# A change to a kernel

A Trainium2 kernel in Tile. Each change is traced through the code before it is run; then its result is given, and at the end why.

## The inputs

From the reference program:

~~~python
D_MODEL = 2048
BATCH = 1
SEQ = 256
DEPTH = 1
ATTN_WIDTH = D_MODEL // 2
CONV_WIDTH = D_MODEL - ATTN_WIDTH
HEAD_DIM = 128
N_HEADS = ATTN_WIDTH // HEAD_DIM
IN_COLS = 3 * ATTN_WIDTH + 2 * CONV_WIDTH
BLOCK = 256
TOP_BLOCKS = 3
Q_CHUNK = 16
CONV_K = 31
N_BUCKETS = 32
MAX_DISTANCE = 128
N_GROUPS = 4
EXPERTS_PER_GROUP = 8
N_EXPERTS = N_GROUPS * EXPERTS_PER_GROUP
EXPERT_TOP_K = 2
D_EXPERT = 256
PLE_DIM = 256
ALPHA = (2 * DEPTH) ** 0.25
BETA = (8 * DEPTH) ** -0.25
LN_EPS = 1e-5
kernel_name = "hymba_moba_conformer_hmoe_deepnorm"
_drawn_inputs = setup_inputs
def setup_inputs(seed: int = 0) -> dict:
    key = jax.random.key(seed)
    ks = jax.random.split(key, 24)
    f32 = jnp.float32
    nrm = lambda k, shape, s: jax.random.normal(k, shape, f32) * s
    return {
        "x": nrm(ks[0], (BATCH, SEQ, D_MODEL), 1.0),
        "p": nrm(ks[1], (DEPTH, BATCH, SEQ, PLE_DIM), 1.0),
        "w_in": nrm(ks[2], (DEPTH, D_MODEL, IN_COLS), D_MODEL ** -0.5),
        "conv_w": nrm(ks[3], (DEPTH, CONV_K, CONV_WIDTH), CONV_K ** -0.5),
        "conv_b": nrm(ks[4], (DEPTH, CONV_WIDTH), 0.02),
        "conv_ln_g": 1.0 + nrm(ks[5], (DEPTH, CONV_WIDTH), 0.02),
        "conv_ln_b": nrm(ks[6], (DEPTH, CONV_WIDTH), 0.02),
        "w_out": nrm(ks[7], (DEPTH, ATTN_WIDTH + CONV_WIDTH, D_MODEL), BETA * D_MODEL ** -0.5),
        "rel_bias": nrm(ks[8], (N_BUCKETS, N_HEADS), 0.5),
        "ln1_g": 1.0 + nrm(ks[9], (DEPTH, D_MODEL), 0.02),
        "ln1_b": nrm(ks[10], (DEPTH, D_MODEL), 0.02),
        "router_g_w": nrm(ks[11], (DEPTH, D_MODEL, N_GROUPS), D_MODEL ** -0.5),
        "router_g_b": nrm(ks[12], (DEPTH, N_GROUPS), 0.01),
        "router_e_w": nrm(ks[13], (DEPTH, D_MODEL, N_EXPERTS), D_MODEL ** -0.5),
        "router_e_b": nrm(ks[14], (DEPTH, N_EXPERTS), 0.01),
        "expert_w_gu": nrm(ks[15], (DEPTH, N_EXPERTS, D_MODEL, 2 * D_EXPERT), D_MODEL ** -0.5),
        "expert_w_down": nrm(ks[16], (DEPTH, N_EXPERTS, D_EXPERT, D_MODEL), BETA * D_EXPERT ** -0.5),
        "ln2_g": 1.0 + nrm(ks[17], (DEPTH, D_MODEL), 0.02),
        "ln2_b": nrm(ks[18], (DEPTH, D_MODEL), 0.02),
        "ple_w": nrm(ks[19], (DEPTH, PLE_DIM, D_MODEL), 0.5 * PLE_DIM ** -0.5),
        "ple_gate_w": nrm(ks[20], (DEPTH, D_MODEL, D_MODEL), D_MODEL ** -0.5),
    }
def setup_inputs(seed=0):
    import zlib
    import numpy as np
    out = dict(_drawn_inputs(seed))
    spreads = {}
    factors = {'conv_b': 3.532,
     'conv_ln_g': 6.003,
     'conv_ln_b': 5.896,
     'router_g_b': 6.491,
     'router_e_b': 5.383,
     'ln2_g': 2.909,
     'ln2_b': 2.928}
    for name, (base, spread) in spreads.items():
        noise = np.random.default_rng([zlib.crc32(name.encode()), seed]).standard_normal(out[name].shape)
        drawn = base * np.exp(spread * noise) if base else spread * noise
        out[name] = __import__('jax').numpy.asarray(drawn.astype(out[name].dtype))
    for name, factor in factors.items():
        out[name] = (out[name] * factor).astype(out[name].dtype)
    return out
~~~

## The kernel

This version passes the check below. Parts that the changes do not touch are left out, as marked.

~~~python
from contextlib import ExitStack, contextmanager
from itertools import product
import numpy as np
import concourse.bass as bass
import concourse.tile as tile
from concourse import mybir
from concourse._compat import with_exitstack
F32 = mybir.dt.float32
F32R = mybir.dt.float32r
I32 = mybir.dt.int32
AF = mybir.ActivationFunctionType
ALU = mybir.AluOpType
AX = mybir.AxisListType
SP = mybir.EngineType.SP
P = 128
T = 256
NT = 2
D = 2048
KT = D // P
# ... lines 20 to 22 left out
NE = 32
EPG = 8
NG = 4
CH = 512
NCH = D // CH
NB = 32
EPS = 1e-5
ALPHA = 2.0 ** 0.25
# ... lines 31 to 37 stand in the diff
AFF_LATE = 300
WOUT = ((0, (0, 1)), (1, (0, 1)), (2, (0, 1)), (0, (2, 3)), (1, (2, 3)), (2, (2, 3)), (3, (0, 1, 2, 3)))
TAPS = 1.6
STEPS = 2.5
XS = 1
DENSE_EVERY = 4
GS = (2, 2)
XTB = 8
TMB = 3
OSB = 4
WARM = (0, 20)
SCB = 3
UB = 6
PTB = 1
WSB = 3
def _t5_bucket(n):
    n = np.maximum(n, 0)
# ... lines 55 to 59 left out
def _constants():
    cols, where = [], {}
    def put(name, a):
# ... lines 63 to 65 left out
        cols.append(full)
# ... lines 67 to 93 left out
_SMALLS = (("convw", CT * CONV_K), ("convb", CT), ("clng", CT), ("clnb", CT), ("relb", NH),
           ("rw", KT * 36), ("rb", 36), ("g1c", KT), ("b1c", KT), ("g2c", KT), ("b2c", KT), ("pT", 2 * T))
# ... lines 96 to 103 left out
def tile_trunk(ctx, tc, xT, x, smalls, consts, win_m, win_v, wout, lnrows,
               gu, dn, plew, wgate, out):
    nc = tc.nc
    PE, ACT, DVE, POOL = nc.tensor, nc.scalar, nc.vector, nc.gpsimd
    @contextmanager
    def later(off):
        p = tc.cur_priority
        tc.cur_priority = p + off
        yield
        tc.cur_priority = p
    base = ctx.enter_context(tc.tile_pool(name="base", bufs=1))
    ringp = ctx.enter_context(tc.tile_pool(name="ring", bufs=RING))
    ps = ctx.enter_context(tc.tile_pool(name="ps", bufs=1, space=bass.MemoryType.PSUM))
    dram = ctx.enter_context(tc.tile_pool(name="dram", bufs=1, space=bass.MemoryType.DRAM))
    wsp = ctx.enter_context(tc.tile_pool(name="ws", bufs=WSB))
    rp = ctx.enter_context(tc.tile_pool(name="rp", bufs=1, side="right"))
    NC1 = _CE
    cst = base.tile([P, NC1], F32, name="cst")
# ... lines 122 to 129 stand in the diff
    def C(name):
        o, n = _CW[name]
        return cst[:, o:o + n] if o < NC1 else cst2[:, o - NC1:o - NC1 + n]
    def S_(name):
        o, n = _SW[name]
# ... lines 135 to 142 stand in the diff
        ACT.copy(h, src)
        return DVE.tensor_tensor(l, src, h.bitcast(F32), op=ALU.subtract)
    taps = []
    due, turn = [0.0], [0]
    rate = [TAPS]
    def step():
        turn[0] = 1 - turn[0]
        i = turn[0] if len(taps) > 1 else 0
        if next(taps[i], taps) is taps:
            taps.pop(i)
    def fill(ins):
        due[0] = min(due[0] + rate[0], 4 * rate[0]) if taps else 0.0
        with tc.issue_after(ins.ins):
# ... lines 156 to 158 left out
    def wsplit(src, name):
        h = wsp.tile([P, CH], F32R, tag="wh", name=f"{name}h")
        l = wsp.tile([P, CH], F32R, tag="wl", name=f"{name}l")
        fill(split(src, h, l))
        return h, l
    @contextmanager
    def in_order():
        traced = nc.cur_bb.bb.instructions
        mark = traced[-1]
        yield
# ... lines 169 to 178 left out
    def tok(t):
        return slice(t * P, (t + 1) * P)
    def mm_tok(outs, xh_, xl_, wh, wl, first, last):
        for t, o in enumerate(outs):
            PE.matmul(o, xh_(t), wh, start=first, stop=False)
            PE.matmul(o, xl_(t), wh, start=False, stop=False)
        for t, o in enumerate(outs):
            PE.matmul(o, xh_(t), wl, start=False, stop=last)
    def mm_last(outs, xh_, xl_, items):
        for t, o in enumerate(outs):
            for i, (kt, wh, wl) in enumerate(items):
                PE.matmul(o, xh_(kt, t), wh, start=False, stop=False)
                PE.matmul(o, xl_(kt, t), wh, start=False, stop=False)
                PE.matmul(o, xh_(kt, t), wl, start=False, stop=i == len(items) - 1)
    def warm(n, name):
        if n:
            o = pst([P, CH], f"warm{name}", "x")
            for _ in range(n):
                PE.matmul(o[:, :P], C("ident"), C("ident"), start=True, stop=True)
    def rstd_of(var, r, tmp, n):
        ACT.activation(r, var, AF.Sqrt, bias=epsc, scale=1.0)
        DVE.tensor_scalar(tmp, var, EPS, None, op0=ALU.add)
        DVE.reciprocal(r, r)
        if n is None:
            DVE.tensor_tensor(tmp, tmp, r, op=ALU.mult)
            DVE.tensor_tensor(tmp, tmp, r, op=ALU.mult)
        else:
            for t in range(n):
                c = slice(t, t + 1)
                DVE.scalar_tensor_tensor(tmp[:, c], r[:, c], r[:, c], tmp[:, c], op0=ALU.mult, op1=ALU.mult)
        DVE.tensor_scalar(tmp, tmp, -0.5, 1.5, op0=ALU.mult, op1=ALU.add)
        DVE.tensor_tensor(r, r, tmp, op=ALU.mult)
    wa0 = ringp.tile([P, D], F32, tag="ring", name="wa0")
    wg0 = ringp.tile([P, D], F32, tag="ring", name="wg0")
    xstage = [ringp.tile([P, D], F32, tag="ring", name=f"xT{i}") for i in range(2)]
    for q in range(4):
        qs, hs = slice(q * CH, (q + 1) * CH), slice(q % 2 * 1024, (q % 2 + 1) * 1024)
        nc.sync.dma_start(wa0[:, qs], win_m[24, :, qs])
        nc.sync.dma_start(xstage[q // 2][:, hs], xT[q // 2, :, hs])
        nc.sync.dma_start(wg0[:, qs], win_m[32, :, qs])
    xh = [ap.tile([P, 8, T], F32R, name=f"xh{i}") for i in range(2)]
    xl = [ap.tile([P, 8, T], F32R, name=f"xl{i}") for i in range(2)]
    def x_split(q):
        i = q // 2
        for k in range(q % 2 * 4, q % 2 * 4 + 4, XS):
            ks = slice(k, k + XS)
# ... lines 225 to 232 stand in the diff
            before(hf)
        for k in range(4):
            kt = hf * 4 + k
            a, b = X(kt)
            PE.matmul(o, wh[:, k * P:(k + 1) * P], a, start=kt == 0, stop=False)
            PE.matmul(o, wh[:, k * P:(k + 1) * P], b, start=False, stop=False)
        for k in range(4):
            kt = hf * 4 + k
            PE.matmul(o, wl[:, k * P:(k + 1) * P], X(kt)[0], start=False, stop=kt == KT - 1)
    def projT(m, name, between=(), w=None):
        w = w or load(win_m[m], f"w{name}")
# ... lines 244 to 267 left out
    def running(total, each, c):
        if c == 1:
            yield DVE.tensor_tensor(total, each[0], each[1], op=ALU.add)
        elif c > 1:
            yield DVE.tensor_tensor(total, total, each[c], op=ALU.add)
    for c in range(CT):
# ... lines 274 to 276 left out
        else:
# ... lines 278 to 281 left out
            wa1 = load(win_m[25], "wa1")
# ... lines 283 to 290 left out
        def convolve(c, u, y):
            for k in range(1, CONV_K):
                yield DVE.scalar_tensor_tensor(y, u[:, k:k + T], cw[:, c, k:k + 1], y, op0=ALU.mult, op1=ALU.add)
            yield from running(ysum, [yall[:, i] for i in range(CT)], c)
        taps.append(convolve(c, u, y))
# ... lines 296 to 301 left out
    for c in range(2):
        o = [pst([P, CH], f"pv{c}{t}", "g") for t in range(NT)]
        for g in range(4):
            w = load(win_v[c, g], f"wv{c}{g}")
            for k in range(4):
                kt = g * 4 + k
                wh, wl = wsplit(w[:, k * CH:(k + 1) * CH], f"wsv{c}{kt}")
                a, b = X(kt)
                mm_tok(o, lambda t: a[:, tok(t)], lambda t: b[:, tok(t)], wh, wl, kt == 0, kt == KT - 1)
        for t in range(NT):
            ACT.copy(v[t][:, c * CH:(c + 1) * CH], o[t])
    def conv_norm():
# ... lines 314 to 316 left out
        for c in range(CT):
            yield DVE.tensor_tensor(yall[:, c], yall[:, c], mean, op=ALU.subtract)
            ACT.activation(sq[c], yall[:, c], AF.Square)
            yield from running(ysum, sq, c)
# ... lines 321 to 324 left out
        with tc.issue_after(last_exp[0].ins):
            rstd_of(cvar, crs, ctmp, None)
        yield
        for c in range(CT):
            yield DVE.tensor_tensor(yall[:, c], yall[:, c], crs, op=ALU.mult)
            cs = ap.tile([P, T], F32, tag="sg", bufs=2, name=f"cs{c}")
            with tc.issue_after(last_exp[0].ins):
                last_swish[:] = [
                    ACT.activation(cs, yall[:, c], AF.Silu, bias=S_("clnb")[:, c:c + 1], scale=S_("clng")[:, c:c + 1])]
            yield split(cs, mixh[NH + c], mixl[NH + c])
    last_exp = []
    class Head:
# ... lines 337 to 363 left out
        def values(self):
            h = self.h
            av = pst([P, CH], f"av{h}", "d")[:, :T]
            hs = slice(h * P, (h + 1) * P)
            PE.matmul(av, v[0][:, hs], self.pt[:, 0:T], start=True, stop=False)
            PE.matmul(av[:, P:], v[1][:, hs], self.pt[:, T:], start=False, stop=True)
            split(av, mixh[h], mixl[h])
# ... lines 371 to 388 left out
    def after(first, then):
        for g in first:
            yield from g
        yield from then
# ... lines 393 to 403 left out
    def router_setup():
        nc.sync.dma_start(rw, smalls[:, _SE:_SE + _RN])
        for i, rows in enumerate((lng, lnb)):
            for c in range(NCH):
                nc.sync.dma_start(rows[c], lnrows[i:i + 1, c * CH:(c + 1) * CH].to_broadcast([P, CH]))
                scaled = ACT.mul(rows[c], rows[c], ALPHA)
        with tc.issue_after(scaled.ins):
            ACT.activation(dum, epsc, AF.Sqrt)
        rw3 = R_("rw").rearrange("p (k n) -> p k n", k=KT)
        gW = rw3
        bW = bp.tile([P, KT, 36], F32, name="bW")
        DVE.tensor_tensor(bW, rw3, R_("b1c").unsqueeze(2).to_broadcast([P, KT, 36]), op=ALU.mult)
        DVE.tensor_tensor(gW, rw3, R_("g1c").unsqueeze(2).to_broadcast([P, KT, 36]), op=ALU.mult)
# ... lines 417 to 426 left out
    outs, kept, held = {}, [], []
    for c, gs in WOUT:
        if c not in outs:
            outs[c] = [pst([P, CH], f"po{c}{t}", "d" if c == 2 else "g") for t in range(NT)]
        for g in gs:
            if g == 2:
                drain()
            w = load(wout[c, g], f"wo{c}{g}")
            for k in range(4):
                kt = g * 4 + k
                wh, wl = wsplit(w[:, k * CH:(k + 1) * CH], f"wso{c}{kt}")
                if c == 3 and kt >= KT - WSB:
                    held.append((kt, wh, wl))
                else:
                    mm_tok(outs[c], lambda t: mixh[kt][:, tok(t)], lambda t: mixl[kt][:, tok(t)], wh, wl,
                           kt == 0, kt == KT - 1)
        if held:
            mm_last(outs[c], lambda kt, t: mixh[kt][:, tok(t)], lambda kt, t: mixl[kt][:, tok(t)], held)
        if gs[-1] < 3:
            continue
        if c == 0:
            stA.close()
            sp = stS.enter_context(tc.tile_pool(name="sp", bufs=1))
            bp = stB.enter_context(tc.tile_pool(name="bp", bufs=1))
            rw = bp.tile([P, _RN], F32, name="rw")
            lng = [sp.tile([P, CH], F32, tag="Yh", bufs=4, name=f"lng{c}") for c in range(NCH)]
# ... lines 453 to 458 stand in the diff
            stats(z[t], st1[t], c)
        zT = [sp.tile([P, 2, T], F32, tag="XT", bufs=XTB, name=f"zT{c}{j}") for j in range(2)]
        for j in range(2):
            tp = pst([P, 2, T], f"zp{c}{j}", "x")
            for k, t in product(range(2), range(NT)):
                kt = c * 4 + 2 * j + k
                PE.transpose(tp[:, k, tok(t)], z[t][:, kt * P:(kt + 1) * P], C("ident"))
            (DVE.tensor_copy if c == 3 and j == 1 else ACT.copy)(zT[j], tp)
        kept.append((c, zT))
        if c < 2:
            continue
        if c == 2:
            lgp = [pst([P, CH], f"lgp{t}", "d")[:, :36] for t in range(NT)]
        for t, (c, zT), k in product(range(NT), kept, range(4)):
# ... lines 473 to 480 stand in the diff
            DVE.bn_aggr(mv[:, t], sts[t])
        r = pool.tile([P, NT], F32, name=f"r{name}")
        tmp = pool.tile([P, NT], F32, name=f"rt{name}")
        rstd_of(mv[:, :, 1], r, tmp, NT)
# ... lines 485 to 499 stand in the diff
            ACT.activation(z[t][:, cs], z[t][:, cs], AF.Identity, bias=mvr[t][2], scale=mvr[t][1])
    def turned(c, norm):
        tps_ = []
        for j in range(2):
            tp = pst([P, 2, T], f"tr{norm}{c}{j}", "x")
            for k in range(2):
                kt = c * 4 + j * 2 + k
                for t in range(NT):
                    PE.transpose(tp[:, k, t * P:(t + 1) * P], z[t][:, kt * P:(kt + 1) * P], C("ident"))
            tps_.append(tp)
        return tps_
    def hidden(c, tps_, pool, tag, bufs, norm):
        tmps = []
        for j, tp in enumerate(tps_):
            tmp = pool.tile([P, 2, T], F32, tag=tag, bufs=bufs, name=f"tm{norm}{c}{j}")
            for k in range(2):
                kt = c * 4 + j * 2 + k
                g_, b_ = (gbc[:, 2 * norm + i, kt:kt + 1] for i in range(2))
                if j:
                    DVE.tensor_scalar(tmp[:, k], tp[:, k], g_, b_, op0=ALU.mult, op1=ALU.add)
                else:
                    ACT.activation(tmp[:, k], tp[:, k], AF.Identity, bias=b_, scale=g_)
# ... lines 522 to 532 stand in the diff
            DVE.tensor_tensor(z[t][:, cs], z[t][:, cs], lng[c], op=ALU.mult)
            DVE.tensor_tensor(z[t][:, cs], z[t][:, cs], lnb[c], op=ALU.add)
    order = rp.tile([1, NE], I32, name="order")
    comb = rp.tile([P, NT, NE], F32, name="comb")
    def sources(src):
        kind, i = src
        if kind == "static":
            gs = [gu[i, g] for g in range(4)]
            ds_ = [dn[i, k] for k in range(2)]
        else:
            e = nc.values_load(order[0:1, i:i + 1], engines=[SP], min_val=0, max_val=NE - 1,
                               skip_runtime_bounds_check_because="an expert's index from a permutation")
            gs = [gu[bass.ds(e, 1), g].rearrange("o p f -> (o p) f") for g in range(4)]
            ds_ = [dn[bass.ds(e, 1), k].rearrange("o p f -> (o p) f") for k in range(2)]
        return f"{kind[0]}{i}", gs, ds_
    def down_at(k, n):
        o = k * 1024 + n % 2 * CH
        return slice(o, o + CH)
    last_silu = []
    def activate(nat, w, name):
        at = rp.tile([P, T], F32, tag="at", bufs=2, name=f"at{name}")
        last_silu[:] = [ACT.activation(at, nat[:, :T], AF.Silu)]
        DVE.scalar_tensor_tensor(at, at, w, nat[:, T:], op0=ALU.mult, op1=ALU.mult)
        return at
    class Dense:
        def __init__(self, src, cw_):
            self.cw_ = cw_
# ... lines 560 to 567 stand in the diff
            if kt // 4 not in self.gp:
                self.fetch(kt // 4)
            k = kt % 4
            self.ws[kt] = wsplit(self.gp[kt // 4][:, k * CH:(k + 1) * CH], f"wsg{self.name}{kt}")
        def mm(self, kt):
# ... lines 573 to 582 stand in the diff
                    self.prep(kt)
# ... lines 584 to 589 stand in the diff
            ah = rp.tile([P, 2, T], F32R, tag="dah", name=f"dah{name}")
            al = rp.tile([P, 2, T], F32R, tag="dal", name=f"dal{name}")
            for t in range(NT):
                at = activate(self.F[t], self.cw_(t), f"{name}{t}")
                tp = pst([P, 2, P], f"dtp{name}{t}", "x")
                for k in range(2):
                    PE.transpose(tp[:, k], at[:, k * P:(k + 1) * P], C("ident"))
                split(tp, ah[:, :, t * P:(t + 1) * P], al[:, :, t * P:(t + 1) * P])
            if not hasattr(self, "dp"):
                self.fetch_down()
            dp = self.dp
            for n in range(NCH):
                cs = slice(n * CH, (n + 1) * CH)
                o = [pst([P, CH], f"do{name}{n}{t}", "g") for t in range(NT)]
                for k in range(2):
                    wh, wl = wsplit(dp[n // 2][:, down_at(k, n)], f"wsd{name}{n}{k}")
                    mm_tok(o, lambda t: ah[:, k, tok(t)], lambda t: al[:, k, tok(t)], wh, wl, k == 0, k == 1)
                for t in range(NT):
                    DVE.tensor_tensor(z[t][:, cs], z[t][:, cs], o[t], op=ALU.add)
                if n == 1:
# ... lines 610 to 617 stand in the diff
    perm = bp.tile([NE, NE], F32, name="perm")
    sc = rp.tile([P, 2, NT, NE], F32, name="sc")
    poss = sc[:, 0]
    combs = sc[:, 1]
    def selection():
        G_ = lg[:, :, 0:NG]
        E_ = lg[:, :, NG:]
        off = rt("off", 36)
# ... lines 626 to 673 left out
    def places(pg_, rr, ka, kx, Aas):
# ... lines 675 to 687 left out
        last = DVE.tensor_tensor(comb, comb, cmb2, op=ALU.add)
        tps = pst([P, CH], "tps", "d")
        for t in range(NT):
            PE.transpose(tps[:NE, t * P:(t + 1) * P], pm[:, t], C("ident"))
            PE.transpose(tps[:NE, T + t * P:T + (t + 1) * P], comb[:, t], C("ident"))
        tsb = bp.tile([NE, 2 * T], F32, name="tsb")
        ACT.copy(tsb, tps[:NE])
        srt = pst([P, 2, NT, NE], "srt", "d")
        for i in range(2):
            for t in range(NT):
# ... lines 698 to 704 stand in the diff
            W = P + 64 if G == 4 else P
            io = C("iota1")[:, :M].unsqueeze(1).to_broadcast([P, G, M])
            Sw = sp.tile([P, NT, P], F32, tag="Sw", name=f"Sw{name}{b}")
            for t in range(NT):
                DVE.tensor_tensor(
                    S[:, t, b, :P].rearrange("p (g m) -> p g m", g=G), io,
                    poss[:, t, r0:r0 + G].unsqueeze(2).to_broadcast([P, G, M]), op=ALU.is_equal)
                if G == 4:
                    DVE.tensor_copy(S[:, t, b, P:W], S[:, t, b, :W - P].bitcast(F32))
                DVE.tensor_tensor(
                    Sw[:, t].rearrange("p (g m) -> p g m", g=G),
                    S[:, t, b, :P].bitcast(F32).rearrange("p (g m) -> p g m", g=G),
                    combs[:, t, r0:r0 + G].unsqueeze(2).to_broadcast([P, G, M]), op=ALU.mult)
            wp = pst([P, 2], f"wp{name}{b}", "x")
            for t in range(NT):
                PE.matmul(wp[:, 0:1], Sw[:, t], C("ones")[:, 0:1], start=t == 0, stop=t == 1)
            w = sp.tile([P, 1], F32, tag="w", bufs=4, name=f"w{name}{b}")
            ACT.copy(w, wp[:, 0:1])
            info.append((r0, M, w, S, f"{name}{b}"))
        yield
        for q in range(8):
            xp = pst([P, 2, T], f"xp{name}{q}", "x")
# ... lines 727 to 737 stand in the diff
            ACT.activation(xs[:, 0], xp[:, 0], AF.Identity, bias=gbc[:, 1, kt:kt + 1], scale=gbc[:, 0, kt:kt + 1])
            kt += 1
            DVE.tensor_scalar(xs[:, 1], xp[:, 1], gbc[:, 0, kt:kt + 1], gbc[:, 1, kt:kt + 1],
                              op0=ALU.mult, op1=ALU.add)
            XT.append(xs)
# ... lines 743 to 749 stand in the diff
    odi, dmi, *picked = selection()
    with tc.issue_after(odi.ins), tc.issue_after(dmi.ins):
# ... lines 752 to 759 stand in the diff
    cp = stC.enter_context(tc.tile_pool(name="cp", bufs=1))
# ... lines 761 to 769 stand in the diff
        G = P // M
        st = {128: None, 64: "st64", 32: "st32"}[M]
        srcs = [sources(("rank", r0 + e)) for e in range(G)]
        folds = []
        for e in range(G):
            _, gs, _ = srcs[e]
            s0 = b * P + e * M
            pg = pst([P, CH], f"pg{name}{e}", "g")
            for g in range(4):
                gp = load(gs[g], f"gu{name}{e}{g}")
                for k in range(4):
                    kt = g * 4 + k
                    j = kt % G
                    PE.matmul(pg[j * M:(j + 1) * M], XT[kt // 2][:, kt % 2, s0:s0 + M],
                              gp[:, k * CH:(k + 1) * CH],
                              start=kt < G, stop=kt >= KT - G, tile_position=(0, j * M) if G > 1 else None)
                yield
            if G > 1:
                pgs = cp.tile([P, CH], F32, tag="pgs", bufs=4, name=f"pgs{name}{e}")
                ACT.copy(pgs, pg)
                folds.append(pgs)
# ... lines 791 to 797 left out
        at = activate(nat, w, name)
# ... lines 799 to 804 left out
        for n in range(2 if G == 4 else 1):
            tp = pst([P, CH], f"stp{name}{n}", "x")[:, :T]
            for t in range(NT):
                PE.transpose(tp[:, t * P:(t + 1) * P], S[:, t, b, n * 64:n * 64 + P].bitcast(F32), C("ident"))
            sct = cp.tile([P, T], F32R, tag="sct", bufs=SCB, name=f"sct{name}{n}")
            ACT.copy(sct, tp)
            tabs.append(sct)
# ... lines 812 to 814 left out
        for hf in range(2):
            ns = (2 * hf, 2 * hf + 1)
            closing = done and hf == 1
            if closing:
                for n, t in product(ns, range(NT)):
# ... lines 820 to 822 left out
            Yh = {n: sp.tile([P, CH], F32R, tag="Yh", bufs=4, name=f"Yh{name}{n}") for n in ns}
            Yl = {n: sp.tile([P, CH], F32R, tag="Yl", bufs=4, name=f"Yl{name}{n}") for n in ns}
            for e0 in range(0, G, two):
# ... lines 826 to 828 left out
                for e in es:
                    src = srcs[e][2][hf]
                    if final:
                        dp[e] = ringp.tile([P, D], F32, tag="ring", name=f"dn{name}{e}{hf}")
                        v, sv = (a.rearrange("p (k f) -> p k f", k=2) for a in (dp[e], src))
                        for n in range(2):
                            cs = slice(n * CH, (n + 1) * CH)
                            nc.sync.dma_start(v[:, :, cs], sv[:, :, cs])
                    else:
                        dp[e] = load(src, f"dn{name}{e}{hf}")
# ... lines 839 to 845 left out
                for e in es:
                    yield
            if closing:
                with in_order():
                    for n in ns:
                        split(dps[n], Yh[n], Yl[n])
                        sct = tabs[n % 2 if G == 4 else 0]
                        for t in range(NT):
                            PE.matmul(sums[t, n], sct[:, tok(t)], Yh[n], start=False, stop=False)
                        for t in range(NT):
                            PE.matmul(sums[t, n], sct[:, tok(t)], Yl[n], start=False, stop=True)
                    for n, t in product(ns, range(NT)):
# ... lines 858 to 860 left out
            for n in ns:
                split(dps[n], Yh[n], Yl[n])
            for n in ns:
                for t in range(NT):
                    o = pst([P, CH], f"so{name}{n}{t}", "x")
                    ts_ = slice(t * P, (t + 1) * P)
                    sct = tabs[n % 2 if G == 4 else 0]
                    with tc.issue_after(mmi.ins):
                        PE.matmul(o, sct[:, ts_], Yh[n], start=True, stop=False)
                        PE.matmul(o, sct[:, ts_], Yl[n], start=False, stop=True)
                    zs = z[t][:, n * CH:(n + 1) * CH]
                    DVE.tensor_tensor(zs, zs, o, op=ALU.add)
                    if done:
                        done(t, n)
    st2 = [rp.tile([P, NCH, 6], F32, name=f"st2{t}") for t in range(NT)]
    def done(t, c):
# ... lines 877 to 883 stand in the diff
        pT = pool.tile([P, 2, T], F32, name="pT")
        o_ = _SW["pT"][0]
        nc.sync.dma_start(pT, smalls[:, o_:o_ + 2 * T].rearrange("p (k t) -> p k t", k=2))
        pw = [load(plew[k], f"pw{k}") for k in range(2)]
        ple.extend(pool.tile([P, D], F32, name=f"ple{t}") for t in range(NT))
        yield
        for c in range(NCH):
            cs = slice(c * CH, (c + 1) * CH)
            for t in range(NT):
                pl = pst([P, CH], f"pl{c}{t}", "g")
                for k in range(2):
                    PE.matmul(pl, pT[:, k, t * P:(t + 1) * P], pw[k][:, cs], start=k == 0, stop=k == 1)
                ACT.copy(ple[t][:, cs], pl)
            yield
    nxt, coming = [first], [iter(())]
    for i, (b0, b1, side) in enumerate(PAIRS):
        info, XT = nxt[0]
        def ahead():
            if i + 1 < len(PAIRS):
                info, XT = [], []
                nxt[0] = info, XT
                coming[0] = gather_steps(PAIRS[i + 1][:2], f"p{i + 1}", info, XT)
        def gathering(n):
            for _ in range(n):
                next(coming[0], None)
        last = done if i == len(PAIRS) - 1 else None
        if last:
            stH.close()
            gp_ = ctx.enter_context(tc.tile_pool(name="gp", bufs=1, side="right"))
            sd = embedding(gp_)
        s0 = block(info[0], XT, 0, ahead if b0[1] == 32 else None, last if b0[1] == 32 else None)
        s1 = block(info[1], XT, 1, None if b0[1] == 32 else ahead, None if b0[1] == 32 else last)
        if not last:
            sd = dense(side) if side is not None else iter(())
        if b0[1] == 32:
            m = 0
            for n in range(16):
                next(s0)
                m += 1
                for _ in range((n + 1) * 6 // 16 - n * 6 // 16):
                    next(s1)
                    m += 1
                if m >= DENSE_EVERY:
                    m -= DENSE_EVERY
                    next(sd, None)
            for _ in s1:
                pass
            for _ in s0:
                gathering(GS[0])
                m += 1
                if m >= DENSE_EVERY:
                    m -= DENSE_EVERY
                    next(sd, None)
        else:
            n = 0
            for st_ in (s0, s1):
                for _ in st_:
                    gathering(GS[1])
                    n += 1
                    if n % 4 == 2:
                        next(sd, None)
        for _ in sd:
            pass
        gathering(9)
    stC.close()
    stS.close()
    dp_ = ctx.enter_context(tc.tile_pool(name="dp", bufs=1))
    wgp = {g: load(wgate[0, g], f"wg0{g}") for g in (2, 3, 0, 1)}
    g2 = gp_.tile([P, D], F32, name="g2")
    b2 = dp_.tile([P, D], F32, name="b2")
# ... lines 954 to 961 stand in the diff
        ACT.activation(z[0][:, ps_], src[0], AF.Identity, bias=mvr[0][2], scale=mvr[0][1])
        DVE.tensor_scalar(z[1][:, ps_], src[1], mvr[1][0], mvr[1][1], op0=ALU.subtract, op1=ALU.mult)
    def turned2(p):
        tp = pst([P, 2, T], f"trH{p}", "x")
        for k, t in product(range(2), range(NT)):
            kt = 2 * p + k
            PE.transpose(tp[:, k, tok(t)], z[t][:, kt * P:(kt + 1) * P], C("ident"))
        return tp
    def hidden2(p, i, tp):
        tmp = dp_.tile([P, 2, T], F32, tag="tmH", bufs=TMB, name=f"tmH{p}")
        for k in range(2):
            kt = 2 * p + k
            g_, b_ = (gbc[:, 2 + j, kt:kt + 1] for j in range(2))
            if i % 2:
# ... lines 976 to 982 stand in the diff
        gates[kt] = h, l
    def gate_prep(kt):
        if kt not in gates:
            gate_high(kt)
        h, l = gates[kt]
# ... lines 988 to 994 stand in the diff
    pairs = (4, 5, 6, 7, 0, 1, 2, 3)
    order2 = [2 * p + k for p in pairs for k in range(2)]
    NP = len(pairs)
    with in_order():
        for kt in order2[:3]:
            gate_high(kt)
        mvr = norm_stats(st2, dp_, "n2")
        normed(pairs[0])
        normed(pairs[1])
        kt0 = order2[0]
        gate_prep(kt0)
        tps_ = []
        for k in range(2):
            tp = pst([P, T], f"trF{k}", "x")
            for t in range(NT):
                PE.transpose(tp[:, tok(t)], z[t][:, (kt0 + k) * P:(kt0 + k + 1) * P], C("ident"))
            tps_.append(tp)
        tmp = dp_.tile([P, 2, T], F32, tag="tmH", bufs=TMB, name="tmHF")
        ga, ba, gb_, bb = (gbc[:, 2 + j, kt0 + k:kt0 + k + 1] for k in range(2) for j in range(2))
# ... lines 1014 to 1020 stand in the diff
        for i in range(NP):
            gate_mm(order2[2 * i])
            if i == 0:
                turns[1] = turned2(pairs[1])
            if i + 1 < NP:
                hidden2(pairs[i + 1], i + 1, turns.pop(i + 1))
                gate_prep(order2[2 * i + 2])
            if i and i + 2 < NP:
                turns[i + 2] = turned2(pairs[i + 2])
            gate_mm(order2[2 * i + 1])
            if not i:
                turns[2] = turned2(pairs[2])
            if i + 1 < NP:
                gate_prep(order2[2 * i + 3])
            if i + 3 < NP:
                normed(pairs[i + 3])
    def affine(c):
        cs = slice(c * CH, (c + 1) * CH)
        for rows, op in ((g2, ALU.mult), (b2, ALU.add)):
            for t in range(NT):
                yield DVE.tensor_tensor(z[t][:, cs], z[t][:, cs], rows[:, cs], op=op)
    def gated(c, o, n):
        for t in range(NT):
            for h in range(n):
                w = CH // n
                cs, os = slice(c * CH + h * w, c * CH + (h + 1) * w), slice(h * w, (h + 1) * w)
                sg = dp_.tile([P, w], F32, tag=f"osg{n}", bufs=OSB, name=f"osg{c}{t}{h}")
                ACT.activation(sg, o[t][:, os], AF.Sigmoid)
                yield DVE.tensor_tensor(sg, sg, ple[t][:, cs], op=ALU.mult)
                yield DVE.tensor_tensor(sg, sg, z[t][:, cs], op=ALU.add)
                nc.sync.dma_start(out[t * P:(t + 1) * P, cs], sg)
    rate[0] = 1.0
    taps.append(affine(0))
    for c in range(1, NCH):
        taps += [affine(c), gated(c - 1, o, 1)]
        o = [pst([P, CH], f"pe{c}{t}", "g") for t in range(NT)]
        held = []
        for kt in range(KT):
            if kt % 4 == 0:
                w = load(wgate[c, kt // 4], f"wg{c}{kt // 4}")
            k = kt % 4
            wh, wl = wsplit(w[:, k * CH:(k + 1) * CH], f"wse{c}{kt}")
# ... lines 1063 to 1071 stand in the diff
    f = lambda a: np.ascontiguousarray(np.asarray(a))
    a = {k: np.asarray(v) for k, v in i.items()}
    xx = a["x"][0]
    w = a["w_in"][0]
    d = {}
    d["xT"] = f(xx.T.reshape(2, 8, P, T).transpose(0, 2, 1, 3).reshape(2, P, D))
    d["x"] = f(xx)
    sm = np.zeros((P, _SN), np.float32)
# ... lines 1080 to 1087 left out
    put("rw", rw.reshape(KT, P, 36).transpose(1, 0, 2))
    put("rb", np.concatenate([a["router_g_b"][0], a["router_e_b"][0]])[None])
    put("g1c", a["ln1_g"][0].reshape(KT, P).T)
    put("b1c", a["ln1_b"][0].reshape(KT, P).T)
    put("g2c", a["ln2_g"][0].reshape(KT, P).T)
    put("b2c", a["ln2_b"][0].reshape(KT, P).T)
# ... lines 1094 to 1097 left out
    d["win_m"] = f(w.reshape(KT, P, 40, P).transpose(2, 1, 0, 3).reshape(40, P, D))
    def chunks(m, nc_):
        return f(m.reshape(4, 4, P, nc_, CH).transpose(3, 0, 2, 1, 4).reshape(nc_, 4, P, D))
    d["win_v"] = chunks(w[:, 2048:3072], 2)
    d["wout"] = chunks(a["w_out"][0], NCH)
    d["lnrows"] = f(np.stack([a["ln1_g"][0], a["ln1_b"][0], a["ln2_g"][0], a["ln2_b"][0]]))
    d["gu"] = f(a["expert_w_gu"][0].reshape(NE, 4, 4, P, CH).transpose(0, 1, 3, 2, 4).reshape(NE, 4, P, D))
    d["dn"] = f(a["expert_w_down"][0].reshape(NE, 2, P, 2, 1024).transpose(0, 3, 2, 1, 4).reshape(NE, 2, P, D))
    d["plew"] = f(a["ple_w"][0].reshape(2, P, D))
    d["wgate"] = chunks(a["ple_gate_w"][0], NCH)
    return d
def kernel(**inputs):
    import concourse.bacc as _bacc
    import concourse.tile as _tile
    from concourse.bass_utils import run_bass_kernel_spmd as _run
    nc = _bacc.Bacc("TRN2", target_bir_lowering=False, num_devices=1)
    arrays, args = {}, []
    for name, a in _layout(inputs).items():
        arrays[f"in_{name}_dram"] = a
        args.append(nc.dram_tensor(f"in_{name}_dram", a.shape, mybir.dt.from_np(a.dtype), kind="ExternalInput").ap())
    o = nc.dram_tensor("out_0_dram", (T, D), F32, kind="ExternalOutput").ap()
# ... lines 1119 to 1121 left out
    return r.results[0]["out_0_dram"].reshape(1, T, D)
~~~

## The check

Each version is built for the chip and then run in the instruction-level simulator with its race detector on. The run must end, and the outputs must be finite and agree with the reference within bounds. A version can fail by a data race, a semaphore race, a deadlock, NaN or inf, wrong values, a read of memory that it has not written, or a refusal by the build. The simulator fills memory that was never written with NaN and refuses most reads of bytes that still belong to an earlier tile. Tile gives a tile its slot at its first write; tiles of one tag take their slots in the order in which the code first writes them, while other ready work may be reordered; a deadlock over slots is found when the kernel is built. The race detector takes semaphore waits and drains, with what follows from them, as order. Queue order serves between TensorE's matmuls and transposes, except in the row-tile case below; on another engine it does not order a compute instruction's write after an earlier compute instruction's read, whatever the distance. It also counts as data races, when nothing orders them, two engines on one PSUM bank and 32-partition quadrant, reads included; two matmuls from different row tiles of one tiling mode into one bank and quadrant; and two Pool instructions in which different Q7 cores both read or both write the same 16 partitions, the cores being counted from each operand's start partition. A wait on an engine's compute instruction covers its earlier compute instructions. Most reads of SBUF or PSUM bytes last written under another tensor's name are refused, padding included.

## Change 1, to the kernel above

~~~diff
--- before.py
+++ after.py
@@ -31,7 +31,7 @@
 SCALE = P ** -0.5
 RING = 7
 RESIDENT = 0
-AHEAD = 3
+AHEAD = 1
 PAIRS = (((15, 32), (3, 128), "resident"), ((7, 64), (9, 64), 0), ((19, 32), (4, 128), 1),
          ((11, 64), (13, 64), None), ((23, 32), (5, 128), 2), ((27, 32), (6, 128), None))
 HID_LATE = 0
@@ -122,8 +122,8 @@
     z = [base.tile([P, D], F32, name=f"z{t}") for t in range(NT)]
     epsc = base.tile([P, 1], F32, name="epsc")
     DVE.memset(epsc, EPS)
-    stM, stA, stB, stS = (ExitStack() for _ in range(4))
-    mp = stM.enter_context(tc.tile_pool(name="mp", bufs=1, side="right"))
+    stA, stB, stS, stH = (ExitStack() for _ in range(4))
+    mp = ctx.enter_context(tc.tile_pool(name="mp", bufs=1, side="right"))
     ap = stA.enter_context(tc.tile_pool(name="ap", bufs=1))
     cst2 = ap.tile([P, _CONST.shape[1] - NC1], F32, name="cst2")
     sml = ap.tile([P, _SE], F32, name="sml")
@@ -135,8 +135,8 @@
         return sml[:, o:o + n]
     def pst(shape, name, tag):
         return ps.tile(shape, F32, tag=tag, bufs={"g": 4, "d": 2, "x": 2}[tag], name=name)
-    def load(src, name):
-        t = ringp.tile([P, D], F32, tag="ring", name=name)
+    def load(src, name, into=None):
+        t = into or ringp.tile([P, D], F32, tag="ring", name=name)
         nc.sync.dma_start(t, src)
         return t
     def split(src, h, l):
@@ -225,8 +225,10 @@
             split(xstage[i].rearrange("p (k t) -> p k t", k=8)[:, ks], xh[i][:, ks], xl[i][:, ks])
     def X(kt):
         return xh[kt // 8][:, kt % 8], xl[kt // 8][:, kt % 8]
-    mixh = [mp.tile([P, T], F32R, name=f"mixh{i}") for i in range(KT)]
-    mixl = [mp.tile([P, T], F32R, name=f"mixl{i}") for i in range(KT)]
+    def halves(name):
+        return [[mp.tile([P, 2, T], F32R, tag=f"{i}{p}", name=f"{name}{i}{p}") for p in range(KT // 2)] for i in "hl"]
+    mixes = halves("mix")
+    mixh, mixl = ([m[i // 2][:, i % 2] for i in range(KT)] for m in mixes)
     def quarter(o, w, hf, name, before=None):
         wh, wl = wsplit(w[:, hf * CH:(hf + 1) * CH], f"ws{name}{hf}")
         if before:
@@ -453,6 +455,7 @@
             lnb = [sp.tile([P, CH], F32, tag="Yl", bufs=4, name=f"lnb{c}") for c in range(NCH)]
             st1 = [bp.tile([P, NCH, 6], F32, name=f"st1{t}") for t in range(NT)]
             gW, gb = router_setup()
+            hhp = stH.enter_context(tc.tile_pool(name="hhp", bufs=1, side="right"))
         for t in range(NT):
             cs = slice(c * CH, (c + 1) * CH)
             DVE.scalar_tensor_tensor(z[t][:, cs], z[t][:, cs], ALPHA, outs[c][t], op0=ALU.mult, op1=ALU.add)
@@ -473,8 +476,6 @@
             kt = c * 4 + k
             PE.matmul(lgp[t], zT[k // 2][:, k % 2, tok(t)], gW[:, kt], start=kt == 0, stop=kt == KT - 1)
         kept = []
-    stM.close()
-    hp = ctx.enter_context(tc.tile_pool(name="hp", bufs=1, side="right"))
     def norm_stats(sts, pool, name):
         mv = pool.tile([P, NT, 2], F32, name=f"mv{name}")
         for t in range(NT):
@@ -485,15 +486,13 @@
         nmr = pool.tile([P, NT], F32, name=f"nmr{name}")
         DVE.scalar_tensor_tensor(nmr, mv[:, :, 0], -1.0, r, op0=ALU.mult, op1=ALU.mult)
         return [(mv[:, t, 0:1], r[:, t:t + 1], nmr[:, t:t + 1]) for t in range(NT)]
-    hTh = hp.tile([P, KT, T], F32R, name="hTh")
-    hTl = hp.tile([P, KT, T], F32R, name="hTl")
-    stH = ExitStack()
-    hhp = stH.enter_context(tc.tile_pool(name="hhp", bufs=1, side="right"))
-    hh = [hhp.tile([P, D], F32R, name=f"hh{t}") for t in range(NT)]
-    hl = [hhp.tile([P, D], F32R, name=f"hl{t}") for t in range(NT)]
+    hTh, hTl = halves("hT")
+    hh, hl = [], []
     gbc = rp.tile([P, 4, KT], F32, name="gbc")
     for i, n in enumerate(("g1c", "b1c", "g2c", "b2c")):
         DVE.tensor_copy(gbc[:, i], R_(n))
+    def hT(a, kt):
+        return lambda t: a[kt // 2][:, kt % 2, tok(t)]
     def first_norm(c):
         cs = slice(c * CH, (c + 1) * CH)
         for t in range(NT):
@@ -522,11 +521,16 @@
             tmps.append(tmp)
         for j, tmp in enumerate(tmps):
             kt = c * 4 + j * 2
-            split(tmp, hTh[:, kt:kt + 2], hTl[:, kt:kt + 2])
-    def first_split(c):
-        cs = slice(c * CH, (c + 1) * CH)
-        for t in range(NT):
+            split(tmp, hTh[kt // 2], hTl[kt // 2])
+    def first_split():
+        for t in range(NT):
+            hh.append(hhp.tile([P, D], F32R, tag="hh", bufs=4, name=f"hh{t}"))
+            hl.append(hhp.tile([P, D], F32R, tag="hh", bufs=4, name=f"hl{t}"))
+        for c, t in product(range(NCH), range(NT)):
+            cs = slice(c * CH, (c + 1) * CH)
             split(z[t][:, cs], hh[t][:, cs], hl[t][:, cs])
+            if c % 2 and t:
+                yield
     def first_affine(c):
         cs = slice(c * CH, (c + 1) * CH)
         for t in range(NT):
@@ -560,8 +564,8 @@
             self.name, self.gs, self.ds_ = sources(src)
             self.gp, self.ws = {}, {}
             self.at = 0
-        def fetch(self, g):
-            self.gp[g] = load(self.gs[g], f"gu{self.name}{g}")
+        def fetch(self, g, into=None):
+            self.gp[g] = load(self.gs[g], f"gu{self.name}{g}", into)
         def fetch_down(self):
             self.dp = [load(self.ds_[k], f"dn{self.name}{k}") for k in range(2)]
         def prep(self, kt):
@@ -573,10 +577,10 @@
             if kt == 0:
                 self.F = [pst([P, CH], f"F{self.name}_{t}", "g") for t in range(NT)]
             wh, wl = self.ws.pop(kt)
-            mm_tok(self.F, lambda t: hTh[:, kt, tok(t)], lambda t: hTl[:, kt, tok(t)], wh, wl,
+            mm_tok(self.F, hT(hTh, kt), hT(hTl, kt), wh, wl,
                    kt == 0, kt == KT - 1)
             self.at = kt + 1
-        def steps(self):
+        def first_half(self):
             while self.at < KT:
                 kt = self.at
                 if kt not in self.ws:
@@ -584,6 +588,8 @@
                 self.mm(kt)
                 if self.at % 4 == 0:
                     yield
+        def steps(self):
+            yield from self.first_half()
             yield from self.down()
         def down(self):
             name = self.name
@@ -610,8 +616,10 @@
                     yield
             yield
     resident = Dense(("static", RESIDENT), lambda t: comb[:, t, RESIDENT:RESIDENT + 1])
-    for g in range(AHEAD):
-        resident.fetch(g)
+    for g in range(4):
+        resident.fetch(g, hhp.tile([P, D], F32, tag="hh", bufs=4, name=f"pre{g}"))
+    if AHEAD:
+        resident.fetch_down()
     def rt(name, n):
         return bp.tile([P, NT, n], F32, name=name)
     lg = rt("lg", 36)
@@ -698,7 +706,7 @@
                 PE.matmul(srt[:, i, t], tsb[:, i * T + t * P:i * T + (t + 1) * P], perm, start=True, stop=True)
         DVE.tensor_copy(sc, srt)
         return last
-    def gather_steps(blocks, name, info, XT):
+    def gather_steps(blocks, name, info, XT, whole=False):
         S = sp.tile([P, NT, 2, 192], F32R, tag="S", bufs=1, name=f"S{name}")
         for b, (r0, M) in enumerate(blocks):
             G = P // M
@@ -727,11 +735,12 @@
             for k in range(2):
                 kt = q * 2 + k
                 i = 0
+                parts = (z,) if whole else (hh, hl)
                 for t in range(NT):
-                    for hx in (hh, hl):
-                        PE.matmul(xp[:, k].rearrange("p (b s) -> p b s", b=2),
-                                  hx[t][:, kt * P:(kt + 1) * P], S[:, t, :, :P],
-                                  start=i == 0, stop=i == 3)
+                    for hx in parts:
+                        sel = S[:, t, :, :P]
+                        PE.matmul(xp[:, k].rearrange("p (b s) -> p b s", b=2), hx[t][:, kt * P:(kt + 1) * P],
+                                  sel.bitcast(F32) if whole else sel, start=i == 0, stop=i == 2 * len(parts) - 1)
                         i += 1
             xs = sp.tile([P, 2, T], F32, tag="XT", bufs=XTB, name=f"XT{name}{q}")
             kt = 2 * q
@@ -743,7 +752,7 @@
             yield
     def gather(blocks, name):
         info, XT = [], []
-        for _ in gather_steps(blocks, name, info, XT):
+        for _ in gather_steps(blocks, name, info, XT, True):
             pass
         return info, XT
     mvr = norm_stats(st1, bp, "n1")
@@ -752,8 +761,6 @@
         weighed = places(*picked)
     for c in range(NCH):
         first_norm(c)
-        with tc.issue_after(weighed.ins):
-            first_split(c)
     first = gather(PAIRS[0][:2], "p0")
     stB.close()
     stC = ExitStack()
@@ -761,9 +768,14 @@
     with later(HID_LATE):
         for c in range(NCH):
             hidden(c, turned(c, 0), cp, "pgs", 4, 0)
-    with later(AFF_LATE):
+    def settled():
+        yield from resident.first_half()
+        yield from first_split()
         for c in range(NCH):
             first_affine(c)
+            if c % 2:
+                yield
+        yield from resident.down()
     sums = {}
     def block(info, XT, b, before_down=None, done=None):
         r0, M, w, S, name = info
@@ -877,7 +889,7 @@
         stats(z[t], st2[t], c)
     def dense(side):
         if side == "resident":
-            return resident.steps()
+            return settled()
         return Dense(("rank", side), lambda t: combs[:, t, side:side + 1]).steps()
     ple = []
     def embedding(pool):
@@ -954,8 +966,6 @@
     nc.sync.dma_start(g2, lnrows[2:3].to_broadcast([P, D]))
     nc.sync.dma_start(b2, lnrows[3:4].to_broadcast([P, D]))
     gates = {}
-    def hT(a):
-        return lambda t: a[:, tok(t)]
     def normed(p):
         ps_, n, o_ = slice(p * 256, (p + 1) * 256), p // 2, p % 2 * 256
         src = [sums[t, n][:, o_:o_ + 256] if (t, n) in sums else z[t][:, ps_] for t in range(NT)]
@@ -976,7 +986,7 @@
                 DVE.tensor_scalar(tmp[:, k], tp[:, k], g_, b_, op0=ALU.mult, op1=ALU.add)
             else:
                 ACT.activation(tmp[:, k], tp[:, k], AF.Identity, bias=b_, scale=g_)
-        split(tmp, hTh[:, 2 * p:2 * p + 2], hTl[:, 2 * p:2 * p + 2])
+        split(tmp, hTh[p], hTl[p])
     def gate_high(kt):
         h, l = (wsp.tile([P, CH], F32R, tag=f"w{i}", name=f"wse0{kt}{i}") for i in "hl")
         ACT.copy(h, wgp[kt // 4][:, kt % 4 * CH:(kt % 4 + 1) * CH])
@@ -988,7 +998,7 @@
         DVE.tensor_tensor(l, wgp[kt // 4][:, kt % 4 * CH:(kt % 4 + 1) * CH], h.bitcast(F32), op=ALU.subtract)
     def gate_mm(kt):
         wh, wl = gates.pop(kt)
-        mm_tok(o, hT(hTh[:, kt]), hT(hTl[:, kt]), wh, wl, kt == order2[0], kt == order2[-1])
+        mm_tok(o, hT(hTh, kt), hT(hTl, kt), wh, wl, kt == order2[0], kt == order2[-1])
     with tc.issue_after(last_silu[0].ins):
         ACT.activation(dum, epsc, AF.Sqrt)
     o = [pst([P, CH], f"pe0{t}", "d") for t in range(NT)]
@@ -1014,7 +1024,7 @@
         ACT.activation(tmp[:, 0], tps_[0], AF.Identity, bias=ba, scale=ga)
         DVE.tensor_scalar(tmp[:, 1], tps_[1], gb_, bb, op0=ALU.mult, op1=ALU.add)
         for k in range(2):
-            split(tmp[:, k], hTh[:, kt0 + k], hTl[:, kt0 + k])
+            split(tmp[:, k], hTh[kt0 // 2][:, k], hTl[kt0 // 2][:, k])
         gate_prep(order2[1])
         normed(pairs[2])
         turns = {}
@@ -1063,9 +1073,9 @@
             if c == NCH - 1 and kt >= KT - WSB:
                 held.append((kt, wh, wl))
             else:
-                mm_tok(o, hT(hTh[:, kt]), hT(hTl[:, kt]), wh, wl, kt == 0, kt == KT - 1)
+                mm_tok(o, hT(hTh, kt), hT(hTl, kt), wh, wl, kt == 0, kt == KT - 1)
         drain()
-    mm_last(o, lambda kt, t: hTh[:, kt, tok(t)], lambda kt, t: hTl[:, kt, tok(t)], held)
+    mm_last(o, lambda kt, t: hT(hTh, kt)(t), lambda kt, t: hT(hTl, kt)(t), held)
     for _ in gated(NCH - 1, o, 2):
         pass
 def _layout(i):
~~~

### Trace

1. The hunks, in order.
 - `AHEAD` goes from 3 to 1.
 - `stM` goes; `mp` lives to the end on the right side; `stH` is made at the top.
 - `load` gains `into`.
 - `halves` makes 16 tiles `[P, 2, T]` F32R in `mp`, tags `h0`..`h7`, `l0`..`l7`, one buffer each. `mixh`/`mixl` become views of them, and a second call makes `hTh`/`hTl` in the same tags.
 - `hhp` opens in the `c == 0` branch; `hp` goes.
 - `hh`/`hl` become empty lists; `first_split` is a generator that writes 4 tiles of tag `hh`, bufs 4.
 - `Dense.fetch` takes `into`; `steps` is cut into `first_half` and `down`. Four `pre` tiles use tag `hh`; `fetch_down` is called early and takes two ring slots.
 - `gather_steps` gains `whole`, which reads `z` in place of `hh`, `hl`.
 - `first_split` and `first_affine` move from ahead of the pair loop into `settled()`, which `dense("resident")` returns.
 - `hT(a, kt)` replaces slices throughout the gate code.

2. Shapes of the halves. `mixh[i]` is `m[i // 2][:, i % 2]`, `[P, T]`, so `mixh[kt][:, tok(t)]` still gives `[P, 128]`. `hTh[kt // 2]` receives `tmp` `[P, 2, T]` with `kt = c * 4 + j * 2`, which is even, so the pair matches. `hT(hTh, kt)` gives `a[kt // 2][:, kt % 2, tok(t)]`, the same columns as before. Do the old mix contents get overwritten early? The `hT` tile of a tag takes its slot at its first write, in `hidden`, after the last `mixh` read in the output projection; Tile's release covers it. Writers: `hidden`, `hidden2`, and the split at `kt0`. These names hold.

3. Space. Before, `hp` (2 x 16 KiB) plus `hhp` (4 x 8 KiB) stood together with `sp` and `bp`. Now `mp` (16 x 2 KiB) plus `hhp` (4 x 8 KiB) stand with the same pools: 64 KiB either way, and `ap` is closed before `hhp` opens. Right-side nesting is `rp`, `mp`, `hhp`, and later `stH.close()` precedes `gp`. No growth at the peak that the printed lines show.

4. Slots of tag `hh`. First writes run `pre0`..`pre3` (DMA), then `hh0`, `hl0`, `hh1`, `hl1` in `first_split`. The `pre` tiles are read by `prep(kt)` for kt 0..15, all inside `first_half`, which precedes `first_split` in `settled`. The later tiles wait for those reads, and those reads do not depend on `hh`. There is no cycle here. The two early `dn` tiles leave 5 of 7 ring slots for others until `down`; the allocator draws from a free pool, so later loads can turn over those five.

5. First gather, `whole=True`. `parts = (z,)`, i runs 0, 1 per k; `start=i == 0`, `stop=i == 1`. Operands are `z` F32 and `S` bitcast to F32, both fp32 in SBUF, output in PSUM. The k = 0 group is finished before k = 1 starts in the same bank, so the bit-clearing of the second start costs nothing. `z` at this point is normalised but not scaled, which equals `hh + hl`. Legal and right.

6. Is `z` scaled before anything adds to it? Formerly `first_affine` was traced ahead of the pair loop, so every scatter `DVE.tensor_tensor(zs, zs, o, op=ALU.add)` came after it. Now it is traced by `next(sd)`. Run pair 0, `((15, 32), (3, 128), "resident")`, with `DENSE_EVERY = 4`:
 - `s1` is advanced where `(n + 1) * 6 // 16` steps up: n = 2, 5, 7, 10, 13, 15.
 - m: n=2 reaches 4, firing 1; n=5, firing 2; n=8, firing 3; n=11, firing 4; n=14, firing 5; n=15 leaves m = 2, none.
 So `sd` has advanced exactly 5 times when the 16-trip loop ends.

7. What five advances of `settled` do. `resident.at` is 0, since `mm` needs `hT`, which is first written in `hidden` just before. `first_half` yields at `self.at` 4, 8, 12, 16: four advances. The fifth enters `first_split`, does c = 0, 1 for both t, and yields at c = 1, t = 1. Still undone: splits of c = 2, 3 and every `first_affine`.

8. Meanwhile `s1`. With G = 1 it yields four times in the gate loop and once per half in the down part. Its sixth advance at n = 15 resumes after the first half's yield and traces the scatter into `z[t][:, 0:1024]`. Then `for _ in s1: pass` exhausts the generator and traces the second half into `z[t][:, 1024:2048]`. A yield in the left-out lines could shift the sixth advance, but exhaustion still precedes advance 6. `done` is None in pair 0, so the closing branch with `sums` is not taken; the adds really go to `z`.

9. Consequence. Tile orders by trace order, so the hardware faithfully adds `o` first and scales later: z becomes `(z + o) * lng + lnb` in place of `z * lng + lnb + o`. `rows[c]` was multiplied by `ALPHA`, 1.189, so the rank 3 expert's contribution is about 19 % too large. Also, advance 6 splits c = 2, 3 from a `z` that already holds `o`, so `hh`/`hl` columns 1024..2047, which later pairs gather as expert input, are off as well.

10. The rest of `s0`. After each of its yields m grows by one from 2: the second yield gives advance 6, the sixth gives advance 7, the first affine (c = 0, 1). If its down yields are 2 halves x 4 experts, its first half's scatter comes at the fifth, also ahead of the affine. The fault widens.

11. Does the pair 1 gather meet an empty list? `gathering` first runs in the `for _ in s0` loop, after advance 5 appended `hh[0]`, `hh[1]`. q = 0 to 2 read columns 0..767, written by c = 0, 1; advance 6 comes before q = 4 reads column 1024. No IndexError and no unwritten read.

12. Weighing. The data dependencies through `z`, `hh` and the rings are tracked by Tile, so races are not expected. Scatter before scaling is certain on every schedule, since it is the traced order. The values stay finite; the error is about a fifth of one expert's output, plus spoiled inputs to later experts, in a kernel that carries high and low halves for near-fp32 accuracy. The forecast is finite but wrong output.

Verdict before the run: it gives wrong values (chance of passing: 5 in 100).

### Result

The version deadlocked.

~~~text
DeadlockException: Deadlock detected!
Tile Sp1_4875 (needed by I-4877, InstTensorTensor from kernel.py::717) is waiting for a slot of tag 'S' of pool 'sp' (bufs=1); all of that tag's slots are held by Sp0_4262.
Tile wsds011h_5152 (needed by I-5154, InstTensorCopy from kernel.py::143) is waiting for a slot of tag 'wh' of pool 'ws' (bufs=3); all of that tag's slots are held by wsds000h_5118, wsds001h_5128, wsds010h_5142.
Tile Yhp010_4746 (needed by I-4780, InstTensorCopy from kernel.py::143) is waiting for a slot of tag 'Yh' of pool 'sp' (bufs=4); all of that tag's slots are held by lng0_3627, lng1_3628, lng2_3629, lng3_3630.
Tile dpp012_4800 (needed by I-4808, InstMatmult from kernel.py::855) is waiting for a slot of tag 'd' of pool 'ps' (bufs=2); all of that tag's slots are held by dpp010_4744, dpp011_4745.
Tile ats01_5108 (needed by I-5109, InstActivation from kernel.py::558) is waiting for a slot of tag 'at' of pool 'rp' (bufs=2); all of that tag's slots are held by atp00_4839, ats00_5100.
Tile dnp0001_5026 (needed by I-5027, InstDMACopy from kernel.py::140) is waiting for a slot of tag 'ring' of pool 'ring' (bufs=7); all of that tag's slots are held by dnp0000_4863, dnp0010_4865, dnp0020_4940, dnp0030_4942, dnp0101_4806, dns00_4145, dns01_4147.
If the tiles on a line above must be live at the same time, raise bufs= for their tag or give some of them another tag.
  line 1129, in kernel: with _tile.TileContext(nc) as tc:
~~~

## Trying a fix

The Yh line closes the cycle. Tag Yh has 4 buffers, held by lng0 to lng3; Yhp010, pair 0's first scatter tile of block 1, waits for one. Their last reads are in first_affine, which settled() traces on advances 7 and 8. By steps 6 to 8 of the trace only 5 advances come before s1's sixth. That one splits into Yh and adds to z; first_affine must then wait for that add, and the add for Yhp010. The other lines are likely work queued behind this. The new yields in first_split and settled() set it off. A repair can trace all splits, then all scaling, by advance 5, at n=14. Removing those yields does it, while first_half still frees the hh slots first; moving the scaling ahead of the pair loop would undo the interleaving.

~~~diff
--- before.py
+++ after.py
@@ -530,6 +530,4 @@
             cs = slice(c * CH, (c + 1) * CH)
             split(z[t][:, cs], hh[t][:, cs], hl[t][:, cs])
-            if c % 2 and t:
-                yield
     def first_affine(c):
         cs = slice(c * CH, (c + 1) * CH)
@@ -771,9 +769,7 @@
     def settled():
         yield from resident.first_half()
-        yield from first_split()
+        first_split()
         for c in range(NCH):
             first_affine(c)
-            if c % 2:
-                yield
         yield from resident.down()
     sums = {}
~~~

Advance 5 at n=14 now traces every split and every first_affine, so lng and lnb free the Yh and Yl slots before s1's sixth advance at n=15, and z is scaled before any scatter. It then enters down, as on the fifth advance before the change. Left-out yields in block could only delay Yh further. Remaining risks are the two dn tiles held in the ring of 7 and a fault hidden so far; neither shows in the counts, so a pass is likely. Chance of passing: 80 in 100.

The patched version passed the check.

The pass confirms that tracing all splits and all scaling by advance 5 removes the deadlock and gives right values; the patched version was not run on a chip. It cures the fault and gives up the spreading of that work over advances 5 to 8. The count of `s1`'s advances passes over left-out lines of `block`, but a yield there would only end an advance sooner and make the scatter later. Neither hunk was tested alone. The margin is one trip, so a larger `DENSE_EVERY` would need a recount.

## Why change 1 failed

A slot is freed only after its tile's last reader, and that reader must not depend on work that needs the same slot. Here `first_affine`, the last reader of `lng`, must wait through `z` for the scatter's add, and that add needs `Yhp010`, which waits for a slot that `lng` holds. Before the change, `first_affine` was traced ahead of the pair loop, so the last reads of `lng` and `lnb` did not wait for any scatter's add.

On a chip. The build stops while the instructions are being ordered, so no program exists and nothing reaches a chip.

The trace in hindsight. Step 9 found the reversed order but then said "Tile orders by trace order, so the hardware faithfully adds `o` first and scales later". That assumed the order could be scheduled. Step 4 tested the slots of tag `hh`, where "There is no cycle here" holds, and counted those of the ring; no step asked who holds "Yh" and "Yl" when `Yh[n]` is first written.

The printed lines showed it: `lng` is made with `tag="Yh", bufs=4`, `lnb` with `tag="Yl", bufs=4`, and the block's `Yh` and `Yl` use the same pool and tags. Step 12 leaned on the data dependencies that "are tracked by Tile"; that tracking supplies half of the cycle. Its "Scatter before scaling is certain on every schedule" is false in the same way as step 9, since no schedule exists, and so is its forecast of a finite but wrong output.

The counts of steps 6 to 8 hold. The wrong values of step 9 could follow only from a program that was never built; the patched version scales before adding, so it has neither fault.

To carry over. When a change puts a tile's first write ahead of the last reader of an earlier tile of its pool and tag, count the slots of the tag. If none is free without that reader, check that the reader does not itself depend on work that needs the new tile.
